# Two-layer block with three attention kinds and Winograd-form products

A Trainium2 kernel in Tile, and a series of changes to it. Each change is traced through the code, then its result is given.

The kernel streams weight chunks from `wall` or from DRAM `sums` through `raws`, splits each half into high and low F32R parts on Scalar and Vector, and forms every product with these weights as three matmuls into one of eight PSUM banks. The value and output projections use Winograd-form products, whose summed weights are built in DRAM by accumulating Pool DMAs or grown inside a raw tile. The main loop over `chunks` loads two chunks ahead and splits three halves ahead, while generators in `active`, advanced by `tick`, interleave attention heads, normalisation and weight sums. Nearly all working tiles share tag "s" of `slots`. Semaphores come from dependency tracking on SBUF, PSUM and DRAM tiles, so the order of the code decides which write a read sees.

## The inputs

The reference program's inputs, by name, type and shape:

~~~text
x: float32 [1, 512, 2048]
mem: float32 [1, 256, 2048]
w_in: float32 [2, 2048, 8278]
b_forget: float32 [2, 6]
w_mem_kv: float32 [2, 2048, 1024]
w_out: float32 [2, 2048, 2048]
ln_gain: float32 [2, 2048]
ln_bias: float32 [2, 2048]
~~~

## The kernel

This version passes the check below. Parts that the changes do not touch are left out, as marked.

~~~python
import math
from contextlib import ExitStack
import numpy as np
import concourse.bass as bass
import concourse.tile as tile
from concourse import mybir
from concourse._compat import with_exitstack
from concourse.masks import make_identity
F32 = mybir.dt.float32
F32R = mybir.dt.float32r
AF = mybir.ActivationFunctionType
ALU = mybir.AluOpType
AX = mybir.AxisListType
P = 128
DM = 2048
SEQ = 512
NMEM = 256
DEPTH = 2
KT = DM // P
HD = 128
H_FOX, H_DSA, H_MEM = 6, 6, 4
NH = H_FOX + H_DSA + H_MEM
IDX_HEADS, IDX_DIM = 16, 64
TOPK = 128
THETA = 10000.0
LN_EPS = 1e-5
ALPHA = (2 * DEPTH) ** 0.25
NEG = -1e30
TAKEN = -3e38
SCALE = HD ** -0.5
FQ, FK, FV, FG, FL = 0, 768, 1536, 2304, 3072
DQ, DK, DV, DG = 3078, 3846, 4614, 5382
IQ, IK, IW, MQ, MG = 6150, 7174, 7238, 7254, 7766
PACK = {0: (0, 0, 128), 1: (1, 0, 256), 2: (0, 128, 384), 3: (2, 0, 512)}
BANK_W = (512, 256, 512)
PT_PACK = {0: (0, 0), 1: (1, 0), 3: (1, 384), 2: (2, 0)}
PT_W = (512, 512, 256)
HEADS = (("f", 0), ("f", 4), ("f", 5), ("f", 1), ("d", 0), ("d", 1), ("f", 2), ("d", 2), ("d", 3),
         ("f", 3), ("d", 4), ("d", 5))
EARLY = 4
HEAD_CHUNKS = ([(c, h) for h in range(EARLY, H_FOX) for c in ("fq", "fk")]
               + [(c, h) for h in range(H_DSA) for c in ("dq", "dk")])
def head_number(key):
    return key[1] + {"f": 0, "d": H_FOX, "m": H_FOX + H_DSA}[key[0]]
OUT_GROUPS = ((12, 13, 14, 15), *(tuple(head_number(k) for k in HEADS[i:i + 4]) for i in (0, 4, 8)))
ORDER = [n for g in OUT_GROUPS for n in g]
PRODUCTS = {
    "P1": ("a", "A11", (0, 0), ((0, 0, 1), (0, 1, -1))),
    "P7": ("a", "S3", "T3", ((1, 1, -1),)),
    "Q4": ("a", "A22", "T4", ((1, 0, 1),)),
    "P2": ("b", "A12", (1, 0), ((0, 0, 1),)),
    "Q6": ("c", "S2", "T2", ((1, 0, -1),)),
    "Q5": ("c", "S1", "T1", ((1, 1, 1),)),
    "Q3": ("c", "S4", (1, 1), ((0, 1, 1),)),
}
OUT_ORDER = (("P1", 0), ("P1", 1), ("P7", 0), ("P7", 1), ("Q6", 0), ("Q6", 1), ("Q4", 0), ("Q4", 1),
             ("Q5", 0), ("Q5", 1), ("P2", 0), ("Q3", 0), ("P2", 1), ("Q3", 1))
PAIRS = 4
VALUES, GATES = 2, 5
VAL_FIRST = (("P1", 0), ("P1", 1), ("P7", 0), ("P7", 1), ("P2", 0), ("Q6", 0), ("Q6", 1), ("P2", 1),
             ("Q4", 0), ("Q4", 1))
VAL_SECOND = (("Q5", 0), ("Q5", 1), ("Q3", 0), ("Q3", 1))
VAL_CHAIN = {"P1": "d", "P7": "a", "Q6": "a", "Q4": "a", "P2": "b", "Q5": "c", "Q3": "c"}
VAL_OPENS = ("P1", "P7", "P2", "Q5")
VAL_ENDS = ("P1", "Q4", "P2", "Q3")
GROWN = {"Q6": ("P7", (0, 0)), "Q4": ("Q6", (1, 0))}
def layer_chunks(l):
    out = [("small", l, 0, None)]
    for j in range(8):
        out.append(("iq", l, j, IQ + j * P))
    for j in range(H_MEM):
        out += [("mq", l, j, MQ + j * HD), ("mg", l, j, MG + j * HD)]
    out += [("val", l, j, g) for j in range(2 * PAIRS) for g in range(4)]
    for h in range(EARLY, H_FOX):
        out += [("fq", l, h, FQ + h * HD), ("fk", l, h, FK + h * HD)]
    for h in range(H_DSA):
        out += [("dq", l, h, DQ + h * HD), ("dk", l, h, DK + h * HD)]
    for dc in range(4):
        for g in range(4):
            out.append(("out", l, dc, g))
    return out
def all_chunks():
    out = []
    for l in range(DEPTH):
        out += [("mv", l, 0, g) for g in range(4)]
        out += [("mk", l, j, j * HD) for j in range(H_MEM)]
        out += layer_chunks(l)
    return out
def stream():
    wall = all_chunks()
    where = {c: i for i, c in enumerate(wall)}
    out = []
    def product(kind, l, name, pair, gs=(0, 1)):
        right = PRODUCTS[name][2]
        for g in gs:
            if kind == "val" and name in GROWN:
                of, step = GROWN[name]
                src = ("grown", (of, where[kind, l, 2 * pair + step[1], 2 * step[0] + g]))
            elif isinstance(right, str):
                src = ("sum", (kind, l, right, pair, g))
            else:
                src = ("wall", where[kind, l, 2 * pair + right[1], 2 * right[0] + g])
            out.append(({"val": "vs"}.get(kind, kind), l, (name, pair), g, src))
    for i, c in enumerate(wall):
        kind, l, j = c[:3]
        if kind == "out":
            if c == ("out", l, 0, 0):
                for name, pair in OUT_ORDER:
                    product("out", l, name, pair)
        elif kind == "val":
            if c == ("val", l, 0, 0):
                for order in (VAL_FIRST, VAL_SECOND):
                    for pair in range(PAIRS):
                        for name, g in order:
                            product("val", l, name, pair, (g,))
        else:
            out.append((*c, ("wall", i)))
    return out
def value_columns(j):
    c = [np.arange(b, b + EARLY * HD) for b in (FQ, FK)]
    for starts in ({"f": FV, "d": DV}, {"f": FG, "d": DG}):
        c += [np.arange(HD) + starts[k] + h * HD for k, h in HEADS]
    c = np.concatenate(c)
    return c[j * 512:(j + 1) * 512]
def small_columns():
    c = np.zeros(P, np.int64)
    c[0:64] = np.arange(IK, IK + 64)
    c[64:96] = np.tile(np.arange(IW, IW + 16), 2)
    c[96:128] = np.resize(np.arange(FL, FL + H_FOX), 32)
    return c
@with_exitstack
def kernel_body(
    ctx: ExitStack,
    tc: tile.TileContext,
    wall: bass.AP,
    xt_in: bass.AP,
# ... lines 137 to 141 left out
    gcol_in: bass.AP,
    tabs_in: bass.AP,
    out: bass.AP,
):
    nc = tc.nc
    consts = ctx.enter_context(tc.tile_pool(name="consts", bufs=1))
    raws = ctx.enter_context(tc.tile_pool(name="raws", bufs=3))
    whl = ctx.enter_context(tc.tile_pool(name="whl", bufs=4))
    slots = ctx.enter_context(tc.tile_pool(name="slots", bufs=71))
    tiny = ctx.enter_context(tc.tile_pool(name="tiny", bufs=3))
    psum = ctx.enter_context(tc.tile_pool(name="psum", bufs=8, space=bass.MemoryType.PSUM))
    dram = ctx.enter_context(tc.tile_pool(name="dram", bufs=1, space=bass.MemoryType.DRAM))
    ctx.enter_context(tc.manual_schedule())
    count = [0]
    def uid(name):
        count[0] += 1
        return f"{name}_{count[0]}"
    def slot(name, dt=F32, w=512):
        return slots.tile([P, w], dt, tag="s", name=uid(name))
    def bank(name):
        return psum.tile([P, 512], F32, tag="b", name=uid(name))
    def small(name, w, bufs=3):
        return tiny.tile([P, w], F32, tag=name, name=uid(name), bufs=bufs)
    def split(src, hi, lo):
        nc.scalar.activation(hi, src, AF.Copy)
        nc.vector.tensor_tensor(lo, src, hi.bitcast(F32), op=ALU.subtract)
    def product(ps, a, b, start, stop, more=False):
        (ah, al), (bh, bl) = a, b
        nc.tensor.matmul(ps, ah, bh, start=start, stop=False, skip_group_check=more)
        nc.tensor.matmul(ps, ah, bl, start=False, stop=False, skip_group_check=more)
        nc.tensor.matmul(ps, al, bh, start=False, stop=stop, skip_group_check=more)
    chunks = stream()
    raw, parts = {}, {}
    sums = {}
    grows = {}
    place = {c[:4]: i for i, c in enumerate(chunks)}
    for i, (kind, l, j, g, (how, key)) in enumerate(chunks):
        if how == "grown":
            grows[place[kind, l, (key[0], j[1]), g]] = i
    def load_w(i, pieces=1):
        if i < len(chunks) and chunks[i][4][0] != "grown":
            raw[i] = raws.tile([P, DM], F32, tag="raw", name=uid("raw"))
            w = DM // pieces
            kind, key = chunks[i][4]
            src = wall[key] if kind == "wall" else sums[key]
            for c in range(pieces):
                nc.sync.dma_start(raw[i][:, c * w:(c + 1) * w], src[:, c * w:(c + 1) * w])
                if i < 3 and c * 2 % pieces == 0:
                    load_mem(2 * i + c * 2 // pieces)
    def grow_w(i):
        if i in grows:
            n = grows[i]
            nc.gpsimd.dma_start(raw[n], wall[chunks[n][4][1][1]], accum_op=ALU.add,
                                max_dma_last_dim=4 * DM)
    def last_half(i):
        return i >= len(chunks) - 4
    def split_w(n, pieces=1, between=None):
        i, h = divmod(n, 2)
        if i < len(chunks):
            if last_half(i) and n < 2 * len(chunks) - 3:
                parts[n] = []
                for c in range(2):
                    hi, lo = slot("wh", F32R), slot("wl", F32R)
                    split(raw[i][:, h * 1024 + c * 512:h * 1024 + (c + 1) * 512], hi, lo)
                    parts[n].append((hi, lo))
                return
            hi = whl.tile([P, DM // 2], F32R, tag="whi", name=uid("whi"))
            lo = whl.tile([P, DM // 2], F32R, tag="wlo", name=uid("wlo"))
            w = DM // 2 // pieces
            for c in range(pieces):
                r = slice(c * w, (c + 1) * w)
                split(raw[i][:, h * 1024 + c * w:h * 1024 + (c + 1) * w], hi[:, r], lo[:, r])
                if between and c == 0:
                    between()
            parts[n] = (hi, lo)
            if last_half(i):
                parts[n] = [(hi[:, c:c + 512], lo[:, c:c + 512]) for c in (0, 512)]
            if h:
                t = raw.pop(i)
                if i in grows:
                    raw[grows[i]] = t
    mem_raw = {}
    def load_mem(j):
        mem_raw[j] = slot("memraw")
        nc.sync.dma_start(mem_raw[j], memt_in[:, j * 512:(j + 1) * 512])
    memT = {}
    def split_mem(j):
        hi, lo = slot("memh", F32R), slot("meml", F32R)
        split(mem_raw.pop(j), hi, lo)
        memT[j] = (hi, lo)
    xT = {}
    x_raw = {}
    def load_xt(k):
        x_raw[k] = slot("xraw")
        nc.sync.dma_start(x_raw[k], xt_in[:, k * 512:(k + 1) * 512])
    def split_x(k):
        hi, lo = slot("xh", F32R), slot("xl", F32R)
        split(x_raw.pop(k), hi, lo)
        xT[k] = (hi, lo)
    load_w(0, 4)
# ... lines 242 to 245 left out
    ident = consts.tile([P, P], F32, name="ident")
    make_identity(nc, ident)
    warm = psum.tile([P, 512], F32, tag="b", name="warm")
    for n in range(18):
        nc.tensor.transpose(warm[:, (n % 4) * P:(n % 4 + 1) * P], ident, ident)
    mhalf = consts.tile([P, 1], F32, name="mhalf")
    nc.gpsimd.memset(mhalf, -0.5)
    tabs = consts.tile([P, 2, SEQ], F32, name="tabs")
    cos_d, sin_d = (tabs[:, i, :] for i in range(2))
    gcol = consts.tile([P, 2, KT], F32, name="gcol")
    bfc = consts.tile([P, DEPTH], F32, name="bfc")
    def load_tables():
        nc.sync.dma_start(bfc[96:96 + H_FOX, :], bf_in)
        nc.sync.dma_start(gcol.rearrange("p a b -> p (a b)"), gcol_in)
        nc.sync.dma_start(tabs.rearrange("p a b -> p (a b)"), tabs_in[:, :2 * SEQ])
    index_tabs = []
    def load_index_tables():
        for c in (2, 3):
            index_tabs.append(slot("tab"))
            nc.sync.dma_start(index_tabs[-1], tabs_in[:, c * SEQ:(c + 1) * SEQ])
# ... lines 266 to 268 left out
    where = {c: i for i, c in enumerate(all_chunks())}
    def pool_waits():
        mark, seen = small("mark", 1), small("seen", 1)
        nc.vector.tensor_copy(mark, mhalf)
        nc.gpsimd.tensor_tensor(seen, mark, mhalf, op=ALU.mult)
    SUM_STEPS = {"T1": ((0, 0), (0, 1)), "T3": ((0, 1), (1, 1)), "T2": ("T1", (1, 1)),
                 "T4": ("T2", (1, 0))}
    def block(kind, l, pair, g, step):
        return wall[where[kind, l, 2 * pair + step[1], 2 * step[0] + g]]
    def add_weights(key, src):
        nc.gpsimd.dma_start(sums[key], src, accum_op=ALU.add, max_dma_last_dim=4 * DM)
    def weight_sums(kind, l, names, pairs):
        for name in names:
            for n, step in enumerate(SUM_STEPS[name]):
                for pair in pairs:
                    for g in range(2):
                        key = (kind, l, name, pair, g)
                        if isinstance(step, str):
                            src = sums[kind, l, step, pair, g]
                        else:
                            src = block(kind, l, pair, g, step)
                        if now[1] != "values":
                            pool_waits()
                        if n:
                            add_weights(key, src)
                        else:
                            sums[key] = dram.tile([P, DM], F32, name=uid("sum"))
                            nc.gpsimd.dma_start(sums[key], src)
                        yield
    def paced(gen, steps=2):
        n = 0
        for _ in gen:
            n += 1
            while now[1] == "kv":
                yield 1
            yield {"mem": 1, "heads": 1, "out": 3, "index": 1 + now[0]}.get(now[1], steps)
    def all_sums():
        for l in range(DEPTH):
            yield from paced(weight_sums("val", l, ("T3", "T1"), range(PAIRS)))
            while now != (l, "heads"):
                yield 1
            yield from paced(weight_sums("out", l, ("T3", "T1", "T2", "T4"), range(2)))
    crow_d = [dram.tile([H_FOX, SEQ], F32, name=f"crow{l}") for l in range(DEPTH)]
    v_d = {j: dram.tile([SEQ, 512], F32, name=f"v{j}") for j in range(2 * PAIRS)}
    x1_d = dram.tile([SEQ, DM], F32, name="x1")
    active = []
    now = (0, "index")
    before = []
    def begin(gen, wait=0, last=False, whole=False, but=None):
        active.append([wait, gen, last, whole, but])
    def tick(kind=None, half=False):
        for a in sorted(active, key=lambda a: a[2]):
            if half and a[3] or kind and a[4] == kind:
                continue
            if a[0] > 0:
                a[0] -= 1
                continue
            try:
                a[0] = (next(a[1]) or 1) - 1
            except StopIteration:
                active.remove(a)
    def run_all():
        while active:
            tick()
    kmem, vmem, gates, qs, ks = {}, {}, {}, {}, {}
    ys, left = {}, {}
    masks, chosen, making = {}, set(), []
    def gate(key, ps):
        t = slot("tanh")
        nc.scalar.activation(t, ps, AF.Tanh, scale=0.5)
        nc.vector.scalar_tensor_tensor(t, t, 1.0, ps, op0=ALU.add, op1=ALU.mult)
        gates[key] = t
    def heads_out(n, key, po):
        at = ORDER.index(n)
        kh, i, e = at // 8, at % 8 // 2, at % 2
        g = gates.pop(key)
        for t in range(2):
            if e == 0:
                ys[kh, t, i] = slot("y")
            c = slice(t * 256, (t + 1) * 256)
            nc.vector.scalar_tensor_tensor(ys[kh, t, i][:, e * 256:(e + 1) * 256], po[:, c], 0.5,
                                           g[:, c], op0=ALU.mult, op1=ALU.mult)
    def mem_head(l, j):
        q, km = qs.pop(("m", j)), kmem.pop((l, j))
        k2 = (km[:, 0:256], km[:, 256:512])
        ps = [bank("sm"), bank("sm")]
        for qb in range(4):
            product(ps[qb // 2][:, (qb % 2) * 256:(qb % 2 + 1) * 256],
                    tuple(a[:, qb * P:(qb + 1) * P] for a in q), k2, True, True)
        nm, sums, rec = small("nm", 4), small("sums", 4), small("rec", 4)
        pr = [slot("pm"), slot("pm")]
        for b in range(2):
            nc.vector.tensor_reduce(nm[:, 2 * b:2 * b + 2], ps[b].rearrange("p (a k) -> p a k", a=2),
                                    axis=AX.X, op=ALU.max, negate=True)
        nc.vector.tensor_scalar(nm, nm, SCALE, None, op0=ALU.mult)
        for qb in range(4):
            cols = slice((qb % 2) * 256, (qb % 2 + 1) * 256)
            nc.scalar.activation(pr[qb // 2][:, cols], ps[qb // 2][:, cols], AF.Exp,
                                 bias=nm[:, qb:qb + 1], scale=SCALE, accum_out=sums[:, qb:qb + 1])
        yield 1
        nc.vector.reciprocal(rec, sums)
        for qb in range(4):
            cols = slice((qb % 2) * 256, (qb % 2 + 1) * 256)
            nc.scalar.activation(pr[qb // 2][:, cols], pr[qb // 2][:, cols], AF.Copy,
                                 scale=rec[:, qb:qb + 1])
        yield 1
        pt = []
        for m in range(2):
            tp = bank("ptm")
            for qb in range(4):
                c = (qb % 2) * 256 + m * P
                nc.tensor.transpose(tp[:, qb * P:(qb + 1) * P], pr[qb // 2][:, c:c + P], ident)
            hi, lo = slot("pth", F32R), slot("ptl", F32R)
            split(tp, hi, lo)
            pt.append((hi, lo))
        yield 2
        vm = vmem[l]
        if j == H_MEM - 1:
            del vmem[l]
        po = bank("po")
        for m in range(2):
            product(po, tuple(a[:, j * P:(j + 1) * P] for a in vm[m]), pt[m], m == 0, m == 1)
        heads_out(H_FOX + H_DSA + j, ("m", j), po)
    def rope(ps, cos, sin, pairs, rows, name):
        t1, t2 = slot(name), slot(name)
        nc.vector.tensor_tensor(t1[:rows], ps[:rows], cos[:rows], op=ALU.mult)
        for a, b, n in pairs:
            nc.vector.tensor_tensor(t2[a:a + n], ps[b:b + n], sin[b:b + n], op=ALU.mult)
        nc.vector.tensor_tensor(t1[:rows], t1[:rows], t2[:rows], op=ALU.add)
        return t1
    def index_rope(ps, rows, first, eng):
        t1, t2 = slot("rope"), slot("rope")
        cos_i, sin_i = index_tabs
        c = slice(first, SEQ)
        for a, b, n in QUARTERS[:rows // 32]:
            nc.scalar.activation(t2[a:a + n, c], ps[b:b + n, c], AF.Copy)
        nc.vector.tensor_tensor(t1[:rows, c], ps[:rows, c], cos_i[:rows, c], op=ALU.mult)
        nc.vector.tensor_tensor(t2[:rows, c], t2[:rows, c], sin_i[:rows, c], op=ALU.mult)
        eng.tensor_tensor(t1[:rows, c], t1[:rows, c], t2[:rows, c], op=ALU.subtract)
        return t1
    HALVES = ((0, 64, 64), (64, 0, 64))
    QUARTERS = ((0, 32, 32), (32, 0, 32), (64, 96, 32), (96, 64, 32))
# ... lines 411 to 458 left out
    cks, biases = {}, {}
    def load_ck(l, h):
        cks[h] = slot("ck")
        nc.sync.dma_start(cks[h], bass.AP(tensor=crow_d[l].tensor, offset=crow_d[l].offset + h * SEQ,
                                          ap=[[0, P], [1, SEQ]]))
    def forget_bias(l, h):
        ck = cks.pop(h)
        bt = biases[h] = [slot("bt", w=w) for w in BANK_W]
        for qb in range(4):
            b, off, w = PACK[qb]
            c = qb * H_FOX + h
            nc.gpsimd.tensor_scalar(bt[b][:, off:off + w], ck[:, :w], -1 / SCALE,
                                    forget["cq"][:, c:c + 1], op0=ALU.mult, op1=ALU.add)
            d = bt[b][:, off + w - P:off + w]
            nc.gpsimd.affine_select(out=d, in_=d, compare_op=ALU.is_ge, fill=NEG, base=0,
                                    pattern=[[-1, P]], channel_multiplier=1)
        yield 1
# ... lines 476 to 522 left out
    def attend(l, kind, h):
# ... lines 524 to 537 left out
        for qb in (3, 1, 0, 2):
            b, off, w = PACK[qb]
            c = slice(off, off + w)
            nc.vector.tensor_tensor_reduce(pr[b][:, c], ps[b][:, c], bt[b][:, c], -SCALE, -TAKEN,
                                           ALU.add, ALU.min, nm[:, qb:qb + 1])
        for qb in (3, 1, 0, 2):
            b, off, w = PACK[qb]
            nc.scalar.activation(pr[b][:, off:off + w], pr[b][:, off:off + w], AF.Exp,
                                 bias=nm[:, qb:qb + 1], scale=-1.0, accum_out=sums[:, qb:qb + 1])
        def probabilities():
            nc.vector.reciprocal(rec, sums)
            for qb in (3, 1, 0, 2):
                b, off, w = PACK[qb]
                nc.scalar.activation(pr[b][:, off:off + w], pr[b][:, off:off + w], AF.Copy,
                                     scale=rec[:, qb:qb + 1])
        before.append(probabilities)
        n = HEADS.index(key)
        load_head(("g", key), GATES + n // 4, n % 4)
        load_head(("v", key), VALUES + n // 4, n % 4)
        yield 2
        tp = [bank("pt") for _ in range(3)]
        for kt in range(4):
            tb, toff = PT_PACK[kt]
            for qb in range(kt, 4):
                b, off, w = PACK[qb]
                nc.tensor.transpose(tp[tb][:, toff + (qb - kt) * P:toff + (qb - kt + 1) * P],
                                    pr[b][:, off + kt * P:off + (kt + 1) * P], ident)
        pt = []
        for b in range(3):
            w = PT_W[b]
            if w == 512:
                hi, lo = slot("pth", F32R), slot("ptl", F32R)
            else:
                both = slot("pthl", F32R)
                hi, lo = both[:, :w], both[:, w:]
            split(tp[b][:, :w], hi, lo)
            pt.append((hi, lo))
        yield 1
        gate(key, turned(("g", key), "gt"))
        v = slot("vh", F32R), slot("vl", F32R)
        split(vraw.pop(("v", key)), *v)
        yield 1
        po = bank("po")
        for kt in range(4):
            tb, toff = PT_PACK[kt]
            w = SEQ - kt * P
            product(po[:, kt * P:], tuple(a[:, kt * P:(kt + 1) * P] for a in v),
                    tuple(a[:, toff:toff + w] for a in pt[tb]), kt == 0, kt == 3)
        heads_out(head_number(key), key, po)
    def operand(name, i, y):
        left[name, i] = slot("yh", F32R), slot("yl", F32R)
        split(y, *left[name, i])
    def early_operands():
        for i in range(4):
            operand("A11", i, ys[0, 0, i])
            if i % 2:
                yield 1
        yield 1
        for i in range(4):
            operand("S3", i, ys[0, 1, i])
            yield 2
    def first_difference(i):
        a, b = ys[0, 0, i], ys[0, 1, i]
        nc.vector.tensor_tensor(b, a, b, op=ALU.subtract)
# ... lines 602 to 625 left out
    def x_block(t, kh, i, e, part):
        return xT[8 * kh + 2 * i + e][part].bitcast(F32)[:, t * 256:(t + 1) * 256]
    def val_sum(name, i, terms, into=None):
        sums = {t: vx.get((t, i), into) for t, _, _ in terms if isinstance(t, str)}
        dst = vx[name, i] = into or slot("vx")
        for e in range(2):
            d = dst[:, e * 256:(e + 1) * 256]
            halves = [sums[t][:, e * 256:(e + 1) * 256] if isinstance(t, str)
                      else x_block(*t, i, e, h) for t, h, _ in terms]
            acc, signs = halves[0], [op for _, _, op in terms]
            for x, op in zip(halves[1:], signs[1:]):
                nc.vector.tensor_tensor(d, acc, x, op=op)
                acc = d
    def val_hi(name, i):
        hi, lo = vleft[name, i] = slot("vxh", F32R), slot("vxl", F32R)
        nc.scalar.activation(hi, vx[name, i], AF.Copy)
    def val_lo(name, i):
        hi, lo = vleft[name, i]
        nc.vector.tensor_tensor(lo, vx.pop((name, i)), hi.bitcast(F32), op=ALU.subtract)
    def val_operands():
        add, sub = ALU.add, ALU.subtract
        a11, a12, a21, a22 = (0, 0), (0, 1), (1, 0), (1, 1)
        for i in range(4):
            val_sum("S3", i, ((a11, 0, add), (a21, 0, sub), (a11, 1, add), (a21, 1, sub)))
            yield 1
        for i in range(4):
            val_hi("S3", i)
            val_sum("S2", i, (("S3", 0, add), (a22, 0, add), (a22, 1, add)))
            yield 1
            val_lo("S3", i)
            yield 1
        for i in range(4):
            hi, lo = vleft["S2", i] = slot("vxh", F32R), slot("vxl", F32R)
            nc.scalar.activation(hi, vx["S2", i], AF.Copy, scale=-1.0)
            yield 1
            nc.vector.scalar_tensor_tensor(lo, vx["S2", i], -1.0, hi.bitcast(F32),
                                           op0=ALU.mult, op1=ALU.subtract)
        yield from wait_for("P7")
        making.append("S1")
        for n in range(9):
            if n < 4:
                val_sum("S1", n, ((a11, 0, add), ("S2", 0, sub), (a11, 1, add)))
            elif n < 8:
                val_sum("S4", n - 4, ((a12, 0, add), ("S2", 0, sub), (a12, 1, add)),
                        vx.pop(("S2", n - 4)))
            yield 1
            if n == 4:
# ... lines 673 to 681 left out
    def wait_for(name):
        while name not in val_done:
            yield 1
    def val_left(name, i, e, st):
        if name in ("A11", "A12", "A22"):
            t, kh = int(name[1]) - 1, int(name[2]) - 1
            c = t * 256 + st * P
            return tuple(a[:, c:c + P] for a in xT[8 * kh + 2 * i + e])
        c = e * 256 + st * P
        return tuple(a[:, c:c + P] for a in vleft[name, i])
    def val_out(name, pair, ps):
# ... lines 693 to 697 left out
        for st in range(2):
# ... lines 699 to 702 left out
            elif name == "P2":
                d = slot("vraw")
                nc.vector.tensor_tensor(d, ps[st], vraw[m1], op=ALU.add)
                begin(store_v(d, (j, st)), 1)
            elif name == "Q6":
                d, e = slot("vraw"), vraw.pop(m7)
                nc.vector.scalar_tensor_tensor(d, ps[st], -1.0, vraw[m1], op0=ALU.mult,
                                               op1=ALU.subtract)
                nc.vector.tensor_tensor(e, e, d, op=ALU.add)
                begin(store_v(d, (j + 1, 2 + st)), 1)
                begin(store_v(e, (j + 1, st)), 1)
            elif name == "Q4":
                d = vraw.pop(m1)
                nc.vector.tensor_tensor(d, d, ps[st], op=ALU.add)
                begin(store_v(d, (j, 2 + st)), 1)
            else:
                d = slot("vraw")
                nc.scalar.activation(d, ps[st], AF.Copy)
                begin(store_v(d, (j + 1, st + 2 * (name == "Q5")), True), 1)
    stored = {}
    def store_v(t, key, add=False):
        stored[key] = stored.get(key, 0) + 1
        j, st = key
        to = v_d[j][st * P:(st + 1) * P, :]
        if add:
            nc.gpsimd.dma_start(to, t, accum_op=ALU.add)
        else:
            nc.gpsimd.dma_start(to, t)
        yield 1
    def load_head(key, j, c):
        assert all(stored[j, st] == 1 + j % 2 for st in range(4))
        t = vraw[key] = slot("vraw")
        nc.sync.dma_start(t.rearrange("p (s c) -> p s c", s=4),
                          v_d[j].rearrange("(s p) c -> p s c", s=4)[:, :, c * HD:(c + 1) * HD])
    def turned(key, name):
        t = vraw.pop(key)
        tp = bank(name)
        for st in range(4):
            nc.tensor.transpose(tp[:, st * P:(st + 1) * P], t[:, st * P:(st + 1) * P], ident)
        return tp
    def load_qk(h):
        for j in range(2):
            load_head(("qk"[j], h), j, h)
    def qk_head(h):
        for name, to in (("q", qs), ("k", ks)):
            tp = turned((name, h), "qk")
            hi, lo = slot("qh", F32R), slot("ql", F32R)
            split(tp, hi, lo)
            to["f", h] = (hi, lo)
            yield 1
    z, stats = {}, {}
    def load_res(l, st, dc):
        z[st, dc] = slot("z")
        src = x_in if l == 0 else x1_d
        nc.gpsimd.dma_start(z[st, dc], src[st * P:(st + 1) * P, dc * 512:(dc + 1) * 512])
    def norm_stats(st):
        mv, rs = small("mv", 2, bufs=4), small("rs", 1, bufs=4)
        nc.vector.bn_aggr(mv, stats.pop(st).rearrange("p (a b) -> p a b", a=8))
        nc.vector.tensor_scalar(rs, mv[:, 1:2], LN_EPS, None, op0=ALU.add)
        nc.gpsimd.tensor_tensor(rs, rs, mhalf, op=ALU.pow)
        return mv, rs
    rows = {}
    def load_row(l, c, eng):
        for name, src in (("g", gain), ("b", bias)):
            t = rows[name, c] = slot("row")
            eng.dma_start(t, bass.AP(tensor=src.tensor, offset=src.offset + l * DM + c * 512,
                                     ap=[[0, P], [1, 512]]))
    def load_rows(l):
        for c in range(4):
            load_row(l, c, nc.gpsimd)
    def normalise(st, c, mv, rs):
        nc.vector.tensor_scalar(z[st, c], z[st, c], mv[:, 0:1], rs, op0=ALU.subtract, op1=ALU.mult)
    def next_x():
        ms = [norm_stats(st) for st in range(4)]
        for c in range(4):
            for st in range(4):
                normalise(st, c, *ms[st])
            yield 1
        for k in range(KT):
            c, o = divmod(k, 4)
            tp = bank("xt")
            for st in range(4):
                nc.tensor.transpose(tp[:, st * P:(st + 1) * P], z[st, c][:, o * P:(o + 1) * P], ident)
            xf, hi, lo = slot("xf"), slot("xh", F32R), slot("xl", F32R)
            nc.scalar.activation(xf, tp, AF.Identity, bias=gcol[:, 1, k:k + 1],
                                 scale=gcol[:, 0, k:k + 1])
            nc.scalar.activation(hi, xf, AF.Copy)
            eng = nc.gpsimd if k % 2 else nc.vector
            eng.tensor_tensor(lo, xf, hi.bitcast(F32), op=ALU.subtract)
            xT[k] = (hi, lo)
            if k % 2:
                yield 1
        for c in range(4):
            for st in range(4):
                nc.gpsimd.dma_start(x1_d[st * P:(st + 1) * P, c * 512:(c + 1) * 512], z.pop((st, c)))
                if st % 2:
                    yield 1
    def residual_rows(l):
        tiles = [(st, c) for c in range(4) for st in range(4)]
        t = {}
        for n in range(len(tiles) + 1):
            if n:
                st, c = tiles[n - 1]
                d = t.pop(n - 1)
                nc.vector.tensor_tensor(d, d, rows["g", c], op=ALU.mult)
                nc.vector.tensor_tensor(d, d, rows["b", c], op=ALU.add)
                nc.gpsimd.dma_start(x1_d[st * P:(st + 1) * P, c * 512:(c + 1) * 512], d)
                if st == 3:
                    del rows["g", c], rows["b", c]
            if n < len(tiles):
                st, c = tiles[n]
                if st == 0:
                    load_row(l - 1, c, nc.sync)
                t[n] = slot("z")
                nc.sync.dma_start(t[n], x1_d[st * P:(st + 1) * P, c * 512:(c + 1) * 512])
            yield 2
    terms = {}
    def residual(st, dc, ps, sign=1, c=slice(0, 512), last=False):
        t = z[st, dc][:, c]
        op = ALU.add if sign > 0 else ALU.subtract
# ... lines 823 to 833 left out
    def bias_rows(st):
        nc.gpsimd.dma_start(out[st * P:(st + 1) * P, :],
                            bass.AP(tensor=bias.tensor, offset=bias.offset + (DEPTH - 1) * DM,
                                    ap=[[0, P], [1, DM]]))
# ... lines 838 to 861 left out
    RES_LOADS = {0: [(st, dc) for dc in (0, 1) for st in (0, 1)],
                 1: [(st, dc) for dc in (2, 3) for st in (0, 1)], 2: [(2, 1), (3, 1)],
                 3: [(2, 3), (3, 3)], 4: [(2, 0), (3, 0)], 5: [(2, 2), (3, 2)]}
    def rows_product(ps, st, some, start, stop, more=False, c=slice(0, 512)):
        for k, (y, e, w) in enumerate(some):
            r = slice(e * 256 + st * P, e * 256 + (st + 1) * P)
            product(ps[:, c], tuple(a[:, r] for a in y), tuple(a[:, c] for a in w),
                    start and k == 0, stop and k == len(some) - 1, more)
    def weight_cols(n, kk):
        return tuple(a[:, kk * P:(kk + 1) * P] for a in parts[n])
    first = {l: min(i for i, c in enumerate(chunks) if c[1] == l) for l in range(DEPTH)}
    for i, (kind, l, j, col, _) in enumerate(chunks):
# ... lines 874 to 895 left out
        elif kind == "mv":
            if col == 0:
                out_ps = {m: bank("v") for m in range(2)}
        else:
            ps = bank("c")
        for h in range(2):
            n = 2 * i + h
            if h == 0 and i > 0:
                grow_w(i)
                load_w(i + 2)
                if 2 <= i < 6:
                    for k in range(4 * i - 8, 4 * i - 4):
                        load_xt(k)
                elif i == 7:
                    load_tables()
            if n < 6:
                split_mem(n + 2)
            split_w(n + 3)
            for k in range(2 * n - 20, 2 * n - 18) if n < 16 else range(12, 16) if n == 16 else ():
                if k >= 0:
                    split_x(k)
            if kind == "out" and late:
                for e, w in enumerate(parts[n]):
                    kept.append((left[aname, 2 * col + h], e, w))
                    rows_product(zs[0], 0, kept[-1:], len(kept) == 1, h == col == e == 1, not opens)
                if h == col == 1:
                    residual(0, (2, 3)[name == "Q3"], zs[0], last=True)
                if len(kept) == 16:
# ... lines 924 to 926 left out
                    for c in (0, 256):
                        ps = bank("z")
                        c = slice(c, c + 256)
                        rows_product(ps, 1, kept[8:], True, True, c=c)
                        residual(1, 3, ps[:, c], 1, c, True)
# ... lines 932 to 954 left out
            elif kind == "mk":
                for kk in range(8):
                    k = 8 * h + kk
                    m = memT[k // 2]
                    c = (k % 2) * 256
                    product(ps[:, :256], weight_cols(n, kk), tuple(a[:, c:c + 256] for a in m),
                            k == 0, k == KT - 1)
            else:
                cols = slice(P if kind == "iq" else 0, SEQ)
                for kk in range(8):
                    k = 8 * h + kk
                    product(ps[:, cols], weight_cols(n, kk), tuple(a[:, cols] for a in xT[k]),
                            k == 0, k == KT - 1)
            del parts[n]
            if h == 0:
                while before:
                    before.pop(0)()
                tick(kind, kind in ("out", "vs"))
        while before:
            before.pop(0)()
        if kind == "mk":
            t = slot("kmem", F32R)
            split(ps[:, :256], t[:, 0:256], t[:, 256:512])
            kmem[l, j] = t
            if j == 3:
                load_index_tables()
        elif kind == "mv" and col == 3:
            vmem[l] = []
            for m in range(2):
                hi, lo = slot("vh", F32R), slot("vl", F32R)
                split(out_ps[m], hi, lo)
                vmem[l].append((hi, lo))
        elif kind in ("mq", "fq", "fk"):
            hi, lo = slot("qh", F32R), slot("ql", F32R)
            split(ps, hi, lo)
            (ks if kind == "fk" else qs)[kind[0], j] = (hi, lo)
        elif kind in ("dq", "dk"):
            t = rope(ps, cos_d, sin_d, HALVES, P, "rope")
            hi, lo = slot("qh", F32R), slot("ql", F32R)
            split(t, hi, lo)
            (ks if kind == "dk" else qs)["d", j] = (hi, lo)
        elif kind == "mg":
            gate(("m", j), ps)
# ... lines 998 to 1017 left out
        elif kind == "iq":
            t = index_rope(ps, P, P, nc.gpsimd)
            for e in range(2):
                s = slot("iqs", F32R)
                r, o = (slice(0, 64), slice(64, 128)) if e == 0 else (slice(64, 128), slice(0, 64))
                c = slice(P, SEQ)
                nc.scalar.activation(s[r, c], t[r, c], AF.Copy)
                nc.vector.tensor_tensor(s[o, c], t[r, c], s.bitcast(F32)[r, c], op=ALU.subtract)
                idx["q", 2 * j + e] = s
            if j == 3:
                begin(index_scores(l), 2, last=True, but="vs")
            if j == 7:
                index_tabs.clear()
        if kind == "mg":
            begin(mem_head(l, j), whole=True)
        if kind in ("fk", "dk"):
            begin(attend(l, kind[0], j), 1 + ((kind, j) in (("dk", 0), ("dk", 2), ("dk", 4))), whole=True)
        if kind == "mv" and l > 0:
            now = (l, "kv")
        if kind == "small":
            now = (l, "index")
            stored.clear()
            if l == 0:
                begin(all_sums(), whole=True)
        if kind == "mq" and j == 0:
            now = (l, "mem")
        if kind == "vs":
            now = (l, "values")
        if kind == "mg" and j == 0:
            begin(val_operands(), 2, last=True)
        if kind == "vs" and (name, pair, col) == ("Q6", 0, 1):
            begin(top_keys(l), whole=True)
        if kind == "vs" and (name, col) == ("Q3", 1) and pair > 0:
            if pair == 1:
                load_ck(l, 0)
                load_qk(0)
            elif pair == 2:
                begin(qk_head(0), 5)
                begin(forget_bias(l, 0), 2)
            elif pair == 3:
                load_ck(l, 4)
                begin(attend(l, "f", 0), 1, whole=True)
        if kind == "vs" and (name, pair, col) == ("Q3", PAIRS - 1, 1):
            chains.clear()
            val_done.clear()
        if kind == "out" and step == col == 0:
            now = (l, "out")
        if kind == "fq" and j == EARLY:
            now = (l, "heads")
        h, turn = divmod(HEAD_CHUNKS.index((kind, j)) + 2, 4) if (kind, j) in HEAD_CHUNKS else (0, 0)
        if 1 <= h < EARLY:
            if turn == 0:
                load_qk(h)
            elif turn == 1:
                load_ck(l, h)
                begin(qk_head(h), 1)
                begin(forget_bias(l, h), 1)
            elif turn == 2:
                begin(attend(l, "f", h), 1, whole=True)
        if (kind, j) == ("fq", 4):
            load_ck(l, 5)
        if kind == "fq":
            begin(forget_bias(l, j), 1)
        if kind == "dq" and j >= 2:
            first_difference(j - 2)
        if kind == "dq" and j == H_DSA - 1:
            begin(early_operands())
        if kind == "out":
            a = 2 * step + col
            if l == DEPTH - 1 and a == 18:
                load_rows(l)
            if l == DEPTH - 1 and a in (8, 10):
                bias_rows((2, 3)[(a - 8) // 2])
            if l == 0 and 12 <= a < 20:
                load_mem(a - 12)
            if l == 0 and 20 <= a:
                split_mem(a - 20)
            if a == 27:
# ... lines 1096 to 1112 left out
    def one(half):
        inv = (THETA ** (-np.arange(half, dtype=np.float64) / half)).astype(np.float32)
        ang = (np.arange(SEQ, dtype=np.float32)[None, :] * inv[:, None]).astype(np.float32)
        ang = ang.astype(np.float64)
        return np.cos(ang).astype(np.float32), np.sin(ang).astype(np.float32)
# ... lines 1118 to 1124 left out
def kernel(x, mem, w_in, b_forget, w_mem_kv, w_out, ln_gain, ln_bias):
# ... lines 1126 to 1162 left out
    args = [nc.dram_tensor(f"in_{n}_dram", a.shape, mybir.dt.from_np(a.dtype), kind="ExternalInput").ap()
            for n, a in arrays.items()]
    args.append(nc.dram_tensor("out_0_dram", (SEQ, DM), F32, kind="ExternalOutput").ap())
# ... lines 1166 to 1170 left out
~~~

## The check

Each version is built for the chip and then run in the instruction-level simulator with its race detector on. The run must end, and the outputs must be finite and agree with the reference within bounds. A version can fail by a data race (a PSUM bank conflict among them), a semaphore race, a deadlock, NaN or inf, wrong values, a read of memory that it has not written, or a refusal by the build. The simulator fills memory that was never written with NaN and refuses most reads of bytes that still belong to an earlier tile. Tile gives a tile its slot at its first write; tiles of one tag take their slots in the order in which the code first writes them, while other ready work may be reordered; a deadlock over slots is found when the kernel is built.

## Change 1, to the kernel above

This one passes the check and is taken as given; a later change starts from it.

~~~diff
--- before.py
+++ after.py
@@ -64,6 +64,7 @@
 VAL_OPENS = ("P1", "P7", "P2", "Q5")
 VAL_ENDS = ("P1", "Q4", "P2", "Q3")
 GROWN = {"Q6": ("P7", (0, 0)), "Q4": ("Q6", (1, 0))}
+ADD_STEPS = 5
 def layer_chunks(l):
     out = [("small", l, 0, None)]
     for j in range(8):
@@ -145,9 +146,9 @@
 ):
     nc = tc.nc
     consts = ctx.enter_context(tc.tile_pool(name="consts", bufs=1))
-    raws = ctx.enter_context(tc.tile_pool(name="raws", bufs=3))
+    raws = ctx.enter_context(tc.tile_pool(name="raws", bufs=4))
     whl = ctx.enter_context(tc.tile_pool(name="whl", bufs=4))
-    slots = ctx.enter_context(tc.tile_pool(name="slots", bufs=71))
+    slots = ctx.enter_context(tc.tile_pool(name="slots", bufs=67))
     tiny = ctx.enter_context(tc.tile_pool(name="tiny", bufs=3))
     psum = ctx.enter_context(tc.tile_pool(name="psum", bufs=8, space=bass.MemoryType.PSUM))
     dram = ctx.enter_context(tc.tile_pool(name="dram", bufs=1, space=bass.MemoryType.DRAM))
@@ -173,11 +174,14 @@
     chunks = stream()
     raw, parts = {}, {}
     sums = {}
-    grows = {}
+    grows, lends, kept_raw = {}, {}, {}
     place = {c[:4]: i for i, c in enumerate(chunks)}
     for i, (kind, l, j, g, (how, key)) in enumerate(chunks):
         if how == "grown":
             grows[place[kind, l, (key[0], j[1]), g]] = i
+            if j[0] == "Q4":
+                lends[place[kind, l, ("P2", j[1]), g]] = i
+    lent = {i: n for n, i in lends.items()}
     def load_w(i, pieces=1):
         if i < len(chunks) and chunks[i][4][0] != "grown":
             raw[i] = raws.tile([P, DM], F32, tag="raw", name=uid("raw"))
@@ -189,10 +193,17 @@
                 if i < 3 and c * 2 % pieces == 0:
                     load_mem(2 * i + c * 2 // pieces)
     def grow_w(i):
-        if i in grows:
+        if i in grows and grows[i] not in lent:
             n = grows[i]
             nc.gpsimd.dma_start(raw[n], wall[chunks[n][4][1][1]], accum_op=ALU.add,
                                 max_dma_last_dim=4 * DM)
+    def add_w(n):
+        i, h = divmod(n + ADD_STEPS, 2)
+        if i in lent:
+            r = slice(h * 1024, (h + 1) * 1024)
+            nc.vector.tensor_tensor(raw[i][:, r], raw[i][:, r], kept_raw[lent[i]][:, r], op=ALU.add)
+            if h:
+                del kept_raw[lent[i]]
     def last_half(i):
         return i >= len(chunks) - 4
     def split_w(n, pieces=1, between=None):
@@ -220,6 +231,8 @@
                 t = raw.pop(i)
                 if i in grows:
                     raw[grows[i]] = t
+                if i in lends:
+                    kept_raw[i] = t
     mem_raw = {}
     def load_mem(j):
         mem_raw[j] = slot("memraw")
@@ -551,10 +564,11 @@
                 nc.scalar.activation(pr[b][:, off:off + w], pr[b][:, off:off + w], AF.Copy,
                                      scale=rec[:, qb:qb + 1])
         before.append(probabilities)
+        yield 1
         n = HEADS.index(key)
         load_head(("g", key), GATES + n // 4, n % 4)
         load_head(("v", key), VALUES + n // 4, n % 4)
-        yield 2
+        yield 1
         tp = [bank("pt") for _ in range(3)]
         for kt in range(4):
             tb, toff = PT_PACK[kt]
@@ -654,6 +668,7 @@
             yield 1
             val_lo("S3", i)
             yield 1
+        yield 6
         for i in range(4):
             hi, lo = vleft["S2", i] = slot("vxh", F32R), slot("vxl", F32R)
             nc.scalar.activation(hi, vx["S2", i], AF.Copy, scale=-1.0)
@@ -773,6 +788,8 @@
     def normalise(st, c, mv, rs):
         nc.vector.tensor_scalar(z[st, c], z[st, c], mv[:, 0:1], rs, op0=ALU.subtract, op1=ALU.mult)
     def next_x():
+        def store(st, c):
+            nc.gpsimd.dma_start(x1_d[st * P:(st + 1) * P, c * 512:(c + 1) * 512], z.pop((st, c)))
         ms = [norm_stats(st) for st in range(4)]
         for c in range(4):
             for st in range(4):
@@ -791,12 +808,13 @@
             eng.tensor_tensor(lo, xf, hi.bitcast(F32), op=ALU.subtract)
             xT[k] = (hi, lo)
             if k % 2:
+                for st in (o - 1, o) if c else ():
+                    store(st, c - 1)
                 yield 1
-        for c in range(4):
-            for st in range(4):
-                nc.gpsimd.dma_start(x1_d[st * P:(st + 1) * P, c * 512:(c + 1) * 512], z.pop((st, c)))
-                if st % 2:
-                    yield 1
+        for st in range(4):
+            store(st, 3)
+            if st % 2:
+                yield 1
     def residual_rows(l):
         tiles = [(st, c) for c in range(4) for st in range(4)]
         t = {}
@@ -911,6 +929,7 @@
             if n < 6:
                 split_mem(n + 2)
             split_w(n + 3)
+            add_w(n)
             for k in range(2 * n - 20, 2 * n - 18) if n < 16 else range(12, 16) if n == 16 else ():
                 if k >= 0:
                     split_x(k)
~~~

## Change 2, on top of change 1

~~~diff
--- before.py
+++ after.py
@@ -193,7 +193,7 @@
                 if i < 3 and c * 2 % pieces == 0:
                     load_mem(2 * i + c * 2 // pieces)
     def grow_w(i):
-        if i in grows and grows[i] not in lent:
+        if i in grows:
             n = grows[i]
             nc.gpsimd.dma_start(raw[n], wall[chunks[n][4][1][1]], accum_op=ALU.add,
                                 max_dma_last_dim=4 * DM)
~~~

The condition that kept grow_w from issuing its accumulating DMA for chunks listed in lent is removed, while add_w stays as it was. Two things are to be checked: whether raw[n] for each Q4 chunk has its wall block added exactly once before split_w reads it, and whether the DMA of grow_w and the tensor_tensor of add_w on one raw tile are ordered.

Each pair's ten chunks in `VAL_FIRST` sit at p to p + 9, with `P2` at p + 4 and p + 7, `Q6` at p + 5 and p + 6, `Q4` at p + 8 and p + 9. `grows` maps p + 5 to p + 8, so at n = 2p + 10 `grow_w` sends an accumulating DMA of block (1, 0) into `raw[p + 8]`. `kept_raw[p + 4]` is P2's tile, and P2's right operand is (1, 0) as well, the same entry of `wall`. `add_w` adds its halves at n = 2p + 11 and 2p + 12, and `split_w` reads the result at 2p + 13 and 2p + 14. The second `Q4` chunk repeats this one chunk later. The tile holds T2 plus twice the block, where T4 is T2 plus the block once.

The DMA and the `tensor_tensor` write the same tile, with the DMA first in the code, so the Vector add waits for it. Neither update is lost, and both count. `Q4` multiplies A22 by these weights, and `store_v(d, (j, 2 + st))` puts the excess into rows 256 to 511 of every even `v_d`.

Verdict: it gives wrong values.

Result: the version gave wrong values.

~~~text
output 0 (1, 512, 2048): relative error 3.109e-02 (under 2e-2 is asked for); farthest at (0, 259, 1741): 1.4047073125839233 for 2.119495153427124
~~~

## Change 3, to the kernel above

~~~diff
--- before.py
+++ after.py
@@ -773,6 +773,8 @@
     def normalise(st, c, mv, rs):
         nc.vector.tensor_scalar(z[st, c], z[st, c], mv[:, 0:1], rs, op0=ALU.subtract, op1=ALU.mult)
     def next_x():
+        def store(st, c):
+            nc.gpsimd.dma_start(x1_d[st * P:(st + 1) * P, c * 512:(c + 1) * 512], z.pop((st, c)))
         ms = [norm_stats(st) for st in range(4)]
         for c in range(4):
             for st in range(4):
@@ -791,12 +793,13 @@
             eng.tensor_tensor(lo, xf, hi.bitcast(F32), op=ALU.subtract)
             xT[k] = (hi, lo)
             if k % 2:
+                for st in (o - 1, o) if c else ():
+                    store(st, c - 1)
                 yield 1
-        for c in range(4):
-            for st in range(4):
-                nc.gpsimd.dma_start(x1_d[st * P:(st + 1) * P, c * 512:(c + 1) * 512], z.pop((st, c)))
-                if st % 2:
-                    yield 1
+        for st in range(4):
+            store(st, 3)
+            if st % 2:
+                yield 1
     def residual_rows(l):
         tiles = [(st, c) for c in range(4) for st in range(4)]
         t = {}
~~~

The stores of z to x1_d in next_x, formerly all after the transposes, now go out for column c - 1 during the transposes of column c, with the last column afterwards. Two things are to be checked: whether every z[st, c] is stored once and popped only after its last transpose is issued, and whether every x1_d block is stored before residual_rows or load_res reads it.

`c` and `o` come from `divmod(k, 4)`, so an odd `k` has `o` equal to 1 or 3, and `(o - 1, o)` is (0, 1) or (2, 3). For `c` from 1 to 3 these calls store all four row blocks of column `c - 1`; the closing loop stores column 3. That makes 12 + 4 = 16 stores for 16 tiles. The last transpose of `z[st, c - 1]` is issued at k = 4c - 1, its `z.pop` at 4c + 1 or 4c + 3, and column 3 is popped after k = 15. No transpose finds its tile gone.

Counted from the first transposing step, column `c` is now stored in steps 2c + 3 and 2c + 4, where the kernel above has 2c + 9 and 2c + 10. Every store moves six steps earlier, and the diff leaves `residual_rows` and `load_res` alone, so each load still follows its store in the code. The Trainium skill's page "DMA: Bandwidth & Descriptors" says only the full completion count orders dependent DMAs; `x1_d` is a tracked `dram.tile`, so the load gets that wait.

Verdict: it passes the check.

Result: the version passed the check.

## Change 4, to the kernel above

~~~diff
--- before.py
+++ after.py
@@ -64,6 +64,7 @@
 VAL_OPENS = ("P1", "P7", "P2", "Q5")
 VAL_ENDS = ("P1", "Q4", "P2", "Q3")
 GROWN = {"Q6": ("P7", (0, 0)), "Q4": ("Q6", (1, 0))}
+ADD_STEPS = 5
 def layer_chunks(l):
     out = [("small", l, 0, None)]
     for j in range(8):
@@ -145,9 +146,9 @@
 ):
     nc = tc.nc
     consts = ctx.enter_context(tc.tile_pool(name="consts", bufs=1))
-    raws = ctx.enter_context(tc.tile_pool(name="raws", bufs=3))
+    raws = ctx.enter_context(tc.tile_pool(name="raws", bufs=4))
     whl = ctx.enter_context(tc.tile_pool(name="whl", bufs=4))
-    slots = ctx.enter_context(tc.tile_pool(name="slots", bufs=71))
+    slots = ctx.enter_context(tc.tile_pool(name="slots", bufs=67))
     tiny = ctx.enter_context(tc.tile_pool(name="tiny", bufs=3))
     psum = ctx.enter_context(tc.tile_pool(name="psum", bufs=8, space=bass.MemoryType.PSUM))
     dram = ctx.enter_context(tc.tile_pool(name="dram", bufs=1, space=bass.MemoryType.DRAM))
@@ -551,6 +552,7 @@
                 nc.scalar.activation(pr[b][:, off:off + w], pr[b][:, off:off + w], AF.Copy,
                                      scale=rec[:, qb:qb + 1])
         before.append(probabilities)
+        yield 1
         n = HEADS.index(key)
         load_head(("g", key), GATES + n // 4, n % 4)
         load_head(("v", key), VALUES + n // 4, n % 4)
~~~

The raws pool goes from three to four buffers, the slots pool from 71 to 67, attend yields once more before its load_head calls, and an unused ADD_STEPS is defined. Two things are to be checked: whether the tiles alive together in tag "s" never exceed 67 with attend lasting a tick longer, and whether each head's heads_out still runs before its ys tile is read.

`next_x` runs beside layer 1's "mv" and "mk" chunks. At k = 14 tag "s" holds 15 `xh`, 14 `xl`, one `xf`, all 16 `z` tiles, 16 for the eight `memT` pairs, 4 for `vmem` and 1 `kmem` from the first "mk" chunk: 67 of 67. `eng.tensor_tensor(lo, xf, hi.bitcast(F32), op=ALU.subtract)` then first writes `xl`, the 68th.

No holder can leave. `xf` waits for that subtraction. The `z` stores are on Pool behind k = 15's own subtraction, which needs later slots of the tag. The `xh` and `xl` tiles wait for layer 1's products, `vmem` and `kmem` for `mem_head`. `memT` waits for the last "mk" chunk, whose weights Scalar splits after k = 15's `xf`, itself without a slot, and `tc.manual_schedule()` keeps Scalar's instructions in written order. The circle closes, and the fourth raw buffer offers tag "s" nothing.

At the second place, `first_difference(3)` after `dq` 5 reads tiles that head f1 fills. Its `attend` begins after `dq` 0, ten ticking chunks earlier, against a wait of 1 and printed yields of 1, 2, 1 and 1. The extra tick is not what stops the build.

Verdict: it deadlocks.

Result: the version deadlocked.

~~~text
DeadlockException: Deadlock detected!
Tile xl_1930_9259 (needed by I-9262, InstTensorTensor from kernel.py::793) is waiting for a slot of tag 's' of pool 'slots' (bufs=67); all of that tag's slots are held by kmem_1914_9196, memh_1761_8503, memh_1768_8541, memh_1780_8593, memh_1787_8631, memh_1796_8677, memh_1806_8721, memh_1813_8765, memh_1820_8803, meml_1762_8504, meml_1769_8542, meml_1781_8594, meml_1788_8632, meml_1797_8678, meml_1807_8722, meml_1814_8766, meml_1821_8804, vh_1888_9085, vh_1890_9089, vl_1889_9086, vl_1891_9090, xf_1928_9257, xh_1848_8935, xh_1852_8946, xh_1859_8975, xh_1863_8986, xh_1869_9013, xh_1873_9024, xh_ [cut]
If the tiles on a line above must be live at the same time, raise bufs= for their tag or give some of them another tag.
  line 1168, in kernel: with tile.TileContext(nc) as tc:
~~~
